# A change to a kernel

A Trainium2 kernel in Tile. Each change is traced through the code before it is run; then its result is given, and at the end why.

## The inputs

From the reference program:

~~~python
D_MODEL = 1024
BATCH = 1
SEQ = 512
DEPTH = 2
DA_HEADS = 4
DA_QK_DIM = 64
DA_V_DIM = 2 * DA_QK_DIM
DA_ROT_DIM = DA_QK_DIM // 4
ROPE_THETA = 500000.0
Q_BLOCK = 128
RET_HEADS = 4
RET_QK_DIM = 32
RET_V_DIM = 2 * RET_QK_DIM
RET_THETA = 10000.0
RET_CHUNK = 128
POOL_GROUPS = 4
POOL_DIM = 64
POOL_WINDOWS = (2, 4, 8, 16)
DA_WIDTH = DA_HEADS * DA_V_DIM
RET_WIDTH = RET_HEADS * RET_V_DIM
POOL_WIDTH = POOL_GROUPS * POOL_DIM
MIX_WIDTH = DA_WIDTH + RET_WIDTH + POOL_WIDTH
SPLIT_SIZES = (DA_HEADS * 2 * DA_QK_DIM, DA_HEADS * 2 * DA_QK_DIM, DA_WIDTH,
               RET_HEADS * RET_QK_DIM, RET_HEADS * RET_QK_DIM, RET_WIDTH, RET_WIDTH,
               POOL_WIDTH)
IN_WIDTH = 2560
D_FF = 2816
CONV_WIDTH = 3
EPS = 1e-6
HEAD_DIM = 64
N_HEADS_TOTAL = D_MODEL // HEAD_DIM
N_SB_HEADS = N_HEADS_TOTAL // 4
DIL_GROUPS = ((128, 1), (512, 4), (2048, 16))
N_DIL_GROUPS = len(DIL_GROUPS)
HEADS_PER_GROUP = (N_HEADS_TOTAL - N_SB_HEADS) // N_DIL_GROUPS
def setup_inputs(seed=0):
    out = dict(first_inputs(seed))
    for name, value in second_inputs(seed + 1).items():
        if name != "x":
            out[name + "_2"] = value
    return out
def setup_inputs(seed=0):
    import zlib
    import numpy as np
    out = dict(_drawn_inputs(seed))
    spreads = {}
    factors = {'norm_ffn1_2': 4.159, 'norm_mix_2': 3.731, 'norm_ffn2_2': 4.237}
    for name, (base, spread) in spreads.items():
        noise = np.random.default_rng([zlib.crc32(name.encode()), seed]).standard_normal(out[name].shape)
        drawn = base * np.exp(spread * noise) if base else spread * noise
        out[name] = __import__('jax').numpy.asarray(drawn.astype(out[name].dtype))
    for name, factor in factors.items():
        out[name] = (out[name] * factor).astype(out[name].dtype)
    return out
~~~

## The kernel

This version passes the check below. Parts that the changes do not touch are left out, as marked.

~~~python
import math
from contextlib import ExitStack
import ml_dtypes
import numpy as np
import concourse.bass as bass
import concourse.tile as tile
from concourse import mybir
from concourse._compat import with_exitstack
F32 = mybir.dt.float32
F32R = mybir.dt.float32r
BF = mybir.dt.bfloat16
AF = mybir.ActivationFunctionType
OP = mybir.AluOpType
AX = mybir.AxisListType.X
L = 2
D = 1024
T = 512
NT = T // 128
KD = D // 128
FF = 2816
KF = FF // 128
EPS = 1e-6
NEG = -1e30
CHUNK = 1024
MM3 = 640
STAGES = [(kind, l) for l in range(L) for kind in ("mix1", "mlp1")]
STAGES += [(kind, l) for l in range(L) for kind in ("ffn1", "mix2", "ffn2")]
N_CHUNKS = {"mix1": 20 + 8, "mlp1": 2 * KF + KF, "ffn1": 3 * KF, "ffn2": 3 * KF, "mix2": 40 + 4 + 8}
class Stream:
    def __init__(self, nc, raw_pool, split_pool, n_raw, n_split):
        self.nc, self.raw_pool, self.split_pool = nc, raw_pool, split_pool
        self.n_raw, self.n_split = n_raw, n_split
        self.specs, self.raw, self.parts = [], {}, {}
        self.loaded = self.split = self.taken = 0
        self.done = set()
        self.oldest = 0
    def load_ahead(self):
        while self.loaded < len(self.specs) and self.loaded - self.split < self.n_raw:
            t = self.raw_pool.tile([128, CHUNK], F32, name="wraw")
            self.nc.sync.dma_start(t, self.specs[self.loaded])
            self.raw[self.loaded] = t
            self.loaded += 1
    def split_ahead(self):
        while self.split < len(self.specs) and self.split - self.oldest < self.n_split:
            self.load_ahead()
            t = self.raw.pop(self.split)
            hi = self.split_pool.tile([128, CHUNK], F32R, name="whi")
            lo = self.split_pool.tile([128, CHUNK], F32R, name="wlo")
            self.nc.scalar.activation(hi, t, AF.Copy)
            self.nc.vector.tensor_sub(lo, t, hi.bitcast(F32))
            self.parts[self.split] = (hi, lo)
            self.split += 1
            self.load_ahead()
    def take(self):
        i = self.taken
        self.taken += 1
        self.split_ahead()
        return i, self.parts[i]
    def release(self, i):
        self.done.add(i)
        del self.parts[i]
        while self.oldest in self.done:
            self.done.remove(self.oldest)
            self.oldest += 1
        self.split_ahead()
class Block:
    def __init__(self, tc, ctx, a, out):
        self.tc, self.nc, self.a, self.out = tc, tc.nc, a, out
        pool = lambda name, bufs=1, **kw: ctx.enter_context(tc.tile_pool(name=name, bufs=bufs, **kw))
        self.const = pool("const")
        self.keep = pool("keep")
        self.small = pool("small", 4)
        self.gains = pool("gains", 2)
        self.sq = pool("sq", 1)
        raw, parts = pool("wraw", 3), pool("wparts", 4)
        self.psum = pool("psum", 4, space=bass.MemoryType.PSUM)
        ctx.enter_context(tc.manual_schedule())
        self.st = Stream(self.nc, raw, parts, 3, 4)
        self.bg, self.credit = [], 0.0
        self.pending, self.clock = [], 0.0
        self.dense_tag = "a"
    def tick(self, ns):
        self.clock += ns
        while self.pending and self.pending[0][0] <= self.clock:
            self.pending.pop(0)[1]()
        self.credit += ns
        while self.bg and self.credit > 0:
            try:
                self.credit -= next(self.bg[0])
            except StopIteration:
                self.bg.pop(0)
        if not self.bg:
            self.credit = min(self.credit, 0.0)
    def drain(self):
        while self.bg:
            for _ in self.bg.pop(0):
                pass
        self.credit = 0.0
    def bank(self, tag, name):
        return self.psum.tile([128, 512], F32, name=name, tag=tag)
    def flip(self):
        self.dense_tag = "b" if self.dense_tag == "a" else "a"
    def split_to(self, hi, lo, src, copy_from=None):
        self.nc.scalar.activation(hi, src, AF.Copy)
        self.nc.vector.tensor_sub(lo, src, hi.bitcast(F32))
    def rstd(self, out, ss, n):
        w = ss.shape[-1]
        self.nc.gpsimd.tensor_scalar(out, ss, 1.0 / n, EPS, op0=OP.mult, op1=OP.add)
        self.nc.gpsimd.tensor_tensor(out, out, self.mhalf[:, :w], op=OP.pow)
    def load_gain(self, src):
        g = self.gains.tile([128, D], F32, name="gain")
        self.nc.sync.dma_start(g, bass.AP(tensor=src.tensor, offset=src.offset, ap=[[0, 128], [1, D]]))
        return g
    def mm3a(self, ps, w, h, first, last):
        mm = self.nc.tensor.matmul
        mm(ps, w[0], h[0], start=first, stop=False)
        mm(ps, w[0], h[1], start=False, stop=False)
        mm(ps, w[1], h[0], start=False, stop=last)
    def mm3b(self, ps, h, w, first, last):
        mm = self.nc.tensor.matmul
        mm(ps, h[0], w[0], start=first, stop=False)
        mm(ps, h[0], w[1], start=False, stop=False)
        mm(ps, h[1], w[0], start=False, stop=last)
    def square_sum(self, acc, src, scale=1.0):
        s = self.sq.tile([128, 512], BF, name="sqs")
        self.nc.scalar.activation(s, src, AF.Square, scale=scale, accum_out=acc)
    def x_ready(self, t, n, ss):
        self.square_sum(ss[:, n:n + 1], self.X[:, t, n * 512:(n + 1) * 512])
    def new_h(self):
        self.H = (self.keep.tile([128, KD, T], F32R, name="h_hi"), self.keep.tile([128, KD, T], F32R, name="h_lo"))
    def scaled_rows(self, t, ss, gain):
        nc = self.nc
        r = self.small.tile([128, 2], F32, name="rs")
        nc.gpsimd.tensor_add(r[:, 0:1], ss[:, 0:1], ss[:, 1:2])
        self.rstd(r[:, 1:2], r[:, 0:1], D)
        parts = []
        for n in range(2):
            xn = self.small.tile([128, 512], F32, name="xn", bufs=4)
            nc.vector.scalar_tensor_tensor(xn, self.X[:, t, n * 512:(n + 1) * 512], r[:, 1:2],
                                           gain[:, n * 512:(n + 1) * 512], op0=OP.mult, op1=OP.mult)
            parts.append(xn)
        return parts
    def to_h(self, t, parts, tag):
        nc = self.nc
        for n in range(2):
            p = self.psum.tile([128, 4, 128], F32, name="ph", tag=tag)
            for j in range(4):
                nc.tensor.transpose(p[:, j, :], parts[n][:, j * 128:(j + 1) * 128], self.ident)
            hi = self.H[0][:, 4 * n:4 * n + 4, t * 128:(t + 1) * 128]
            lo = self.H[1][:, 4 * n:4 * n + 4, t * 128:(t + 1) * 128]
            self.split_to(hi, lo, p)
    def flush(self, n):
        while self.pending and n > 0:
            self.pending.pop(0)[1]()
            n -= 1
    def fm(self, evacs, halves=False):
        tag = self.dense_tag
        blocks = []
        groups = [evacs] if halves else [[e] for e in evacs]
        for group in groups:
            got = []
            for e in group:
                if not halves:
                    got.append((self.st.take(), self.bank(tag, "pa"), e))
            if halves:
                for h in range(2):
                    self.flush(2 if h == 0 else 4)
                    for j, e in enumerate(group):
                        if h == 0:
                            got.append((self.st.take(), self.bank(tag, "pa"), e))
                        (i, w), ps, _ = got[j]
                        c = slice(h * 256, (h + 1) * 256)
                        self.fm_block(ps, w, c, 256)
                        if h == 1:
                            self.st.release(i)
                            got[j][2](ps)
            else:
                for (i, w), ps, e in got:
                    self.fm_block(ps, w, slice(0, 512), 512)
                    self.st.release(i)
                    e(ps)
    def fm_block(self, ps, w, c, n):
        for k in range(KD):
            wk = [x[:, k * 128:(k + 1) * 128] for x in w]
            self.mm3a(ps[:, c], wk, [x[:, k, c] for x in self.H], k == 0, k == KD - 1)
            self.tick(MM3 * n / 512)
    def tm(self, nk, width, rows, evac, tag, tail=0):
        per = CHUNK // width
        n_chunks = nk // per
        head = max(0, n_chunks - tail)
        ps = [self.psum.tile([128, width], F32, name="pb", tag=tag) for _ in range(NT)]
        def one(w, k, t):
            j = k % per
            wk = [x[:, j * width:(j + 1) * width] for x in w]
            self.mm3b(ps[t], rows(k, t), wk, k == 0, k == nk - 1)
            self.tick(MM3 * width / 512)
        for c in range(head):
            i, w = self.st.take()
            for k in range(c * per, (c + 1) * per):
                for t in range(NT):
                    one(w, k, t)
            self.st.release(i)
        if head == n_chunks:
            for t in range(NT):
                evac(t, ps[t])
            return
        got = [self.st.take() for _ in range(head, n_chunks)]
        for t in range(NT):
            for c, (i, w) in enumerate(got):
                for k in range((head + c) * per, (head + c + 1) * per):
                    one(w, k, t)
                if t == NT - 1:
                    self.st.release(i)
            evac(t, ps[t])
    def finish(self, nk, rows, gain, scale=None, post=None, final=False):
        nc = self.nc
        first, last = self.dense_tag, ("b" if self.dense_tag == "a" else "a")
        ss = [self.small.tile([128, 2], F32, name=f"ss{t}", tag="ss", bufs=8) for t in range(NT)]
        if post is not None:
            y0 = [None] * NT
            ys = [self.small.tile([128, 4], F32, name=f"ys{t}", tag="ss", bufs=8) for t in range(NT)]
        def part0(t, ps):
            if post is None:
                x = self.X[:, t, :512]
                nc.vector.scalar_tensor_tensor(x, ps, scale, x, op0=OP.mult, op1=OP.add)
                self.x_ready(t, 0, ss[t])
            else:
                y0[t] = ps
                self.square_sum(ys[t][:, 0:1], ps)
        def part1(t, ps):
            if post is None:
                x = self.X[:, t, 512:]
                nc.vector.scalar_tensor_tensor(x, ps, scale, x, op0=OP.mult, op1=OP.add)
            else:
                self.square_sum(ys[t][:, 1:2], ps)
                nc.gpsimd.tensor_add(ys[t][:, 2:3], ys[t][:, 0:1], ys[t][:, 1:2])
                self.rstd(ys[t][:, 3:4], ys[t][:, 2:3], D)
                for n, src in ((0, y0[t]), (1, ps)):
                    x = self.X[:, t, n * 512:(n + 1) * 512]
                    z = self.phase.tile([128, 512], F32, name="z", tag=self.z_tag[0], bufs=self.z_tag[1])
                    nc.vector.scalar_tensor_tensor(z, src, ys[t][:, 3:4], post[:, n * 512:(n + 1) * 512],
                                                   op0=OP.mult, op1=OP.mult)
                    nc.vector.tensor_add(x, x, z)
                    if n == 0:
                        self.x_ready(t, 0, ss[t])
            self.x_ready(t, 1, ss[t])
            parts = self.scaled_rows(t, ss[t], gain)
            if final:
                for n in range(2):
                    nc.sync.dma_start(self.out[0, t * 128:(t + 1) * 128, n * 512:(n + 1) * 512], parts[n])
            else:
                self.pending.append((self.clock + 7000, lambda: self.to_h(t, parts, first)))
        self.tm(nk, 512, rows, part0, first, tail=2)
        if not final:
            self.new_h()
        self.tm(nk, 512, rows, part1, last, tail=4)
        self.dense_tag = last
    def begin(self, gain):
        nc = self.nc
        self.new_h()
        for t in range(NT):
            nc.sync.dma_start(self.X[:, t], self.a["x"][0, t * 128:(t + 1) * 128])
        rows = {}
        def chain(t):
            ss = self.small.tile([128, 2], F32, name="ss", tag="ss", bufs=8)
            for n in range(2):
                self.x_ready(t, n, ss)
            rows[t] = self.scaled_rows(t, ss, gain)
        def turn(t):
            self.to_h(t, rows.pop(t), "b")
            if t + 2 < NT:
                chain(t + 2)
        chain(0)
        chain(1)
        self.pending = [(math.inf, lambda t=t: turn(t)) for t in range(NT)]
    def mlp(self, conv, next_gain, final, post=None):
        nc = self.nc
        hid = (self.phase.tile([128, KF, T], F32R, name="hid_hi"), self.phase.tile([128, KF, T], F32R, name="hid_lo"))
        acts = {}
        def put(f, h):
            nc.scalar.activation(hid[0][:, f], h, AF.Copy)
            nc.vector.tensor_sub(hid[1][:, f], h, hid[0][:, f].bitcast(F32))
        def swiglu(i, ps):
            f, up = divmod(i, 2)
            if not up:
                g = self.phase.tile([128, 512], F32, name="act", bufs=3)
                nc.scalar.activation(g, ps, AF.Silu)
                acts[f] = g
            else:
                g = acts.pop(f)
                nc.vector.tensor_mul(g, g, ps)
                put(f, g)
        def conv_gelu(i, ps):
            f, val = divmod(i, 2)
            cw, cb = conv
            c = self.phase.tile([128, 512], F32, name="cv", tag="act", bufs=3)
            nc.scalar.activation(c, ps, AF.Identity, bias=cb[:, i:i + 1], scale=cw[:, 2, i:i + 1])
            for j, s in ((1, 1), (0, 2)):
                nc.vector.scalar_tensor_tensor(c[:, s:], ps[:, :T - s], cw[:, j, i:i + 1], c[:, s:],
                                               op0=OP.mult, op1=OP.add)
            if not val:
                nc.scalar.activation(c, c, AF.Gelu_apprx_tanh)
                acts[f] = c
            else:
                g = acts.pop(f)
                nc.gpsimd.tensor_mul(g, g, c)
                put(f, g)
        e = [lambda ps, i=i: (conv_gelu if conv else swiglu)(i, ps) for i in range(2 * KF)]
        self.fm(e[:4], halves=True)
        self.fm(e[4:])
        self.flip()
        rows = lambda k, t: [x[:, k, t * 128:(t + 1) * 128] for x in hid]
        self.finish(KF, rows, next_gain, scale=0.5, post=post, final=final)
    def mlp1(self, l, next_gain, final):
        nc, a = self.nc, self.a
        cw = self.phase.tile([128, 3, 2 * KF], F32, name="cw")
        cb = self.phase.tile([128, 2 * KF], F32, name="cb")
        nc.sync.dma_start(cw, a["conv_w"][l])
        nc.sync.dma_start(cb, a["conv_b"][l])
        post = self.load_gain(a["norm_mlp_post"][l])
        self.z_tag = ("act", 3)
        self.mlp((cw, cb), next_gain, final, post)
    def ffn(self, l, next_gain, final):
        self.mlp(None, next_gain, final)
    def scratch(self, name):
        return self.phase.tile([128, 512], F32, name=name, tag="scr", bufs=self.n_scr)
    def rope(self, out, ps, mask, cos, sin):
        nc = self.nc
        sh = self.scratch("sh")
        nc.vector.stream_shuffle(sh, ps, mask)
        nc.vector.tensor_mul(out, ps, cos)
        nc.gpsimd.tensor_mul(sh, sh, sin)
        nc.gpsimd.tensor_add(out, out, sh)
    ROPE16 = [i ^ 8 if i < 16 else i for i in range(32)]
    ROPE32 = [i ^ 16 for i in range(32)]
    def fm_parts(self, tag, bufs):
        return [self.phase.tile([128, T], F32R, name=f"{tag}_{s}", tag=tag, bufs=bufs) for s in ("hi", "lo")]
    def load_masks(self):
        self.bg_tag = "b" if self.dense_tag == "a" else "a"
        w = sum(n for _, n in BF_CONSTS)
        t = self.phase.tile([128, w], BF, name="masks")
        self.nc.sync.dma_start(t, self.a["c_bf"])
        at = 0
        for name, width in BF_CONSTS:
            setattr(self, name, t[:, at:at + width])
            at += width
    def mix1(self, l, next_gain, final):
        nc, a, ph = self.nc, self.a, self.phase
        self.n_scr = 10
        self.z_tag = ("scr", 10)
        lam_init = 0.8 - 0.6 * math.exp(-0.3 * l)
        load = nc.sync.dma_start
        self.load_masks()
        rope_da = ph.tile([128, 2, T], F32, name="rope_da", tag="rope")
        load(rope_da, a["c_rope16"])
        lams = ph.tile([128, 4, 64], F32, name="lams")
        for j, name in enumerate(("lambda_q1", "lambda_k1", "lambda_q2", "lambda_k2")):
            s = a[name][l]
            load(lams[:, j], bass.AP(tensor=s.tensor, offset=s.offset, ap=[[0, 128], [1, 64]]))
        cols = ph.tile([128, 8], F32, name="cols")
        load(cols, a["mix_cols"][l])
        pw = ph.tile([128, 2, 64], F32, name="pw")
        load(pw, a["pool_w"][l])
        band = ph.tile([128, 2, 4, 128], F32, name="band")
        load(band, a["c_band"])
        bprev = ph.tile([128, 4, 16], F32, name="bprev")
        load(bprev, a["c_bprev"])
        decay = ph.tile([128, 4, T], F32, name="decay")
        load(decay, a["c_decay"])
        post = self.load_gain(a["norm_mix_post"][l])
        lam = ph.tile([128, 8], F32, name="lam")
        nc.vector.tensor_mul(lams[:, 0], lams[:, 0], lams[:, 1])
        nc.vector.tensor_mul(lams[:, 2], lams[:, 2], lams[:, 3])
        nc.vector.reduce_sum(lam[:, 0:1], lams[:, 0], axis=AX)
        nc.vector.reduce_sum(lam[:, 1:2], lams[:, 2], axis=AX)
        nc.scalar.activation(lam[:, 2:4], lam[:, 0:2], AF.Exp)
        nc.vector.tensor_sub(lam[:, 4:5], lam[:, 3:4], lam[:, 2:3])
        nc.vector.tensor_scalar(lam[:, 5:6], lam[:, 4:5], -lam_init, None, op0=OP.add)
        neglam = lam[:, 5:6]
        nc.vector.tensor_scalar(cols[:, 0:1], cols[:, 0:1], 1.0 - lam_init, None, op0=OP.mult)
        fm = {}
        mix_da = [self.fm_parts("mda", 8) for _ in range(4)]
        v_da = ph.tile([128, NT, 512], F32, name="v_da", tag="v_da")
        vg = ph.tile([128, NT, 512], F32, name="vg")
        u = ph.tile([128, NT, 256], F32, name="u")
        def to_fm(name, mask, tab):
            def evac(ps):
                fm[name] = ph.tile([128, T], F32, name="fm" + name, tag="fm", bufs=10)
                self.rope(fm[name], ps, mask, tab()[:, 0], tab()[:, 1])
            return evac
        def to_tm(dst):
            def evac(t, ps):
                nc.scalar.activation(dst[:, t], ps, AF.Copy)
            return evac
        h_rows = lambda k, t: [x[:, k, t * 128:(t + 1) * 128] for x in self.H]
        da = lambda n: to_fm(n, self.ROPE16, lambda: rope_da)
        self.fm([da("q0"), da("k0"), da("q1"), da("k1")], halves=True)
        self.tm(KD, 512, h_rows, to_tm(v_da), self.dense_tag)
        fm_order = (("q2", "k2"), ("q3", "k3"))
        self.bg.append(self.diff_attention(fm, v_da, neglam, cols[:, 0:1], mix_da))
        for q, k in fm_order:
            self.fm([da(q), da(k)])
        rope_r = ph.tile([128, 2, T], F32, name="rope_r", tag="rope")
        load(rope_r, a["c_rope32"])
        ret = lambda n: to_fm(n, self.ROPE32, lambda: rope_r)
        self.fm([ret("qr"), ret("kr")])
        self.tm(KD, 512, h_rows, to_tm(vg), self.dense_tag)
        self.tm(KD, 256, h_rows, to_tm(u), self.dense_tag)
        self.drain()
        mix_rp = [self.fm_parts("fm", 10) for _ in range(4)]
        self.bg.append(self.retention(fm, vg, decay, cols[:, 2:4], mix_rp))
        self.bg.append(self.pooling(u, band, bprev, pw, cols[:, 4:6], mix_rp))
        self.drain()
        def rows(k, t):
            c = slice(t * 128, (t + 1) * 128)
            return [x[:, c] for x in (mix_da[k] if k < 4 else mix_rp[k - 4])]
        self.finish(KD, rows, next_gain, post=post, final=final)
    def diff_attention(self, fm, v, neglam, gcol, mix):
        nc = self.nc
        units = [(h, t) for h in range(4) for t in range(NT)]
        e, at, rec, o = {}, {}, {}, {}
        def scores(h, t):
            n = 128 * (t + 1)
            q, k = fm[f"q{h}"], fm[f"k{h}"]
            if t == 0:
                rec[h] = self.small.tile([128, NT, 2], F32, name="rec", bufs=3)
            st = self.small.tile([128, 8], F32, name="st")
            es = []
            for m in range(2):
                p = slice(64 * m, 64 * m + 64)
                ps = self.bank(self.bg_tag, "psc")
                d = ps[:, n - 128:n]
                nc.tensor.matmul(d, self.ident_bf, self.causal_qk, start=True, stop=False, skip_group_check=True)
                nc.tensor.matmul(ps[:, :n], q[p, n - 128:n], k[p, :n], start=False, stop=True, skip_group_check=True)
                nc.vector.reduce_max(st[:, m:m + 1], ps[:, :n], axis=AX, negate=True)
                es.append((ps, self.scratch("e")))
            nc.vector.tensor_scalar(st[:, 2:4], st[:, 0:2], 0.125, None, op0=OP.mult)
            for m in range(2):
                ps, x = es[m]
                nc.scalar.activation(x[:, :n], ps[:, :n], AF.Exp, bias=st[:, 2 + m:3 + m], scale=0.125,
                                     accum_out=st[:, 4 + m:5 + m])
            r = rec[h][:, t]
            nc.vector.reciprocal(r, st[:, 4:6])
            nc.vector.scalar_tensor_tensor(st[:, 6:7], r[:, 1:2], st[:, 4:5], neglam, op0=OP.mult, op1=OP.mult)
            x0, x1 = es[0][1], es[1][1]
            nc.vector.scalar_tensor_tensor(x0[:, :n], x1[:, :n], st[:, 6:7], x0[:, :n], op0=OP.mult, op1=OP.add)
            e[h, t] = x0
        def turn(h, t):
            n = 128 * (t + 1)
            x = e.pop((h, t))
            ps = self.bank(self.bg_tag, "pat")
            for b in range(t + 1):
                nc.tensor.transpose(ps[:, b * 128:(b + 1) * 128], x[:, b * 128:(b + 1) * 128], self.ident)
            y = self.scratch("at")
            nc.scalar.activation(y[:, :n], ps[:, :n], AF.Copy)
            at[h, t] = y
        def values(h, t):
            y = at.pop((h, t))
            if t == 0:
                o[h] = self.psum.tile([128, NT, 128], F32, name="po", tag=self.bg_tag)
            for b in range(t + 1):
                nc.tensor.matmul(o[h][:, t], y[:, b * 128:(b + 1) * 128], v[:, b, h * 128:(h + 1) * 128],
                                 start=b == 0, stop=b == t)
        def norm(h):
            x = self.scratch("on").rearrange("p (t d) -> p t d", t=NT)
            nc.vector.tensor_mul(x, o.pop(h), rec[h][:, :, 0:1].to_broadcast([128, NT, 128]))
            s = self.scratch("osq").rearrange("p (t d) -> p t d", t=NT)
            nc.gpsimd.tensor_mul(s, x, x)
            ms = self.small.tile([128, 2, NT], F32, name="oms")
            nc.vector.reduce_sum(ms[:, 0], s, axis=AX)
            self.rstd(ms[:, 1], ms[:, 0], 128)
            nc.gpsimd.tensor_mul(x, x, ms[:, 1, :, None].to_broadcast([128, NT, 128]))
            return x
        def store(h, x):
            ps = self.bank(self.bg_tag, "pot")
            for t in range(NT):
                nc.tensor.transpose(ps[:, t * 128:(t + 1) * 128], x[:, t], self.ident)
            self.split_scaled(mix[h], ps, gcol)
        normed = {}
        for i in range(len(units) + 4):
            if i < len(units):
                scores(*units[i])
                yield 1500
            if 1 <= i <= len(units):
                turn(*units[i - 1])
                yield 1500
# ... lines 487 to 497 left out
    def split_scaled(self, dst, ps, col):
        nc = self.nc
        nc.scalar.activation(dst[0], ps, AF.Identity, bias=0.0, scale=col)
        nc.vector.scalar_tensor_tensor(dst[1], ps, col, dst[0].bitcast(F32), op0=OP.mult, op1=OP.subtract)
    def retention(self, fm, vg, decay, gcols, mix):
# ... lines 503 to 505 left out
        o = [self.psum.tile([128, 2, 4, 64], F32, name=f"pr{j}", tag=self.bg_tag) for j in range(2)]
# ... lines 507 to 509 left out
        def scores(h, b):
            p = slice(32 * h, 32 * h + 32)
            n = T - 128 * b
            ps = self.bank(self.bg_tag, "prs")
            nc.tensor.matmul(ps[:, :n], k[p, b * 128:(b + 1) * 128], q[p, b * 128:], start=True, stop=True)
            x = self.scratch("sd")
            nc.vector.tensor_mul(x[:, :n], ps[:, :n], decay[:, h, :n])
            sd[h, b] = x
        def values(h, b):
            x = sd.pop((h, b))
            for t in range(b, NT):
                j = t // 2
                nc.tensor.matmul(o[j][:, t % 2, h], x[:, (t - b) * 128:(t - b + 1) * 128],
                                 vg[:, b, h * 64:(h + 1) * 64], start=j not in opened, stop=b == t,
                                 skip_group_check=True)
                opened.add(j)
# ... lines 526 to 532 left out
        for j in range(2):
            ps = o[j].rearrange("p t h d -> p (t h) d")
            st = self.small.tile([128, 4, 8], F32, name="rst", bufs=2)
# ... lines 536 to 587 left out
    def mix2(self, l, next_gain, final):
# ... lines 589 to 592 left out
        tri = ph.tile([128, 2, 128], F32, name="tri")
        load(tri, a["c_tri"])
        self.neg_tri, self.neg_ones = tri[:, 0], tri[:, 1]
        rope = ph.tile([128, 2, T], F32, name="rope")
        load(rope, a["c_rope16"])
        nc.scalar.preload_act_table_set("natural_log_exp_and_others")
        v = ph.tile([128, NT, 6, 3, 64], F32, name="v")
        nc.gpsimd.memset(v[:, :, :, 1], 1.0)
        v_sb = ph.tile([128, NT, 256], F32, name="v_sb")
        fm = {}
        new_fm = lambda name: ph.tile([128, T], F32, name="fm" + name, tag="fm", bufs=17)
        def dil(name):
            def evac(ps):
                fm[name] = new_fm(name)
                self.rope(fm[name], ps, self.ROPE16, rope[:, 0], rope[:, 1])
            return evac
        def plain(name, scale):
            def evac(ps):
                fm[name] = new_fm(name)
                nc.scalar.activation(fm[name], ps, AF.Copy, scale=scale)
            return evac
        def v_rows(g):
            def rows(k, t):
                return [self.tokens(x[:, k], g, t) for x in self.H]
            return rows
        def to_v(g):
            def evac(t, ps):
                nc.scalar.activation(v[:, t, 2 * g:2 * g + 2, 0::2], ps.rearrange("p (a b d) -> p a b d", a=2, b=2), AF.Copy)
            return evac
        def to_vsb(t, ps):
            nc.scalar.activation(v_sb[:, t], ps, AF.Copy)
        o_dil = (ph.tile([128, 2, T], F32R, name="od_hi"), ph.tile([128, 2, T], F32R, name="od_lo"))
        o_sb = (ph.tile([128, 2, T], F32R, name="os_hi"), ph.tile([128, 2, T], F32R, name="os_lo"))
# ... lines 626 to 659 left out
        rows = lambda k, t: [x[:, t * 128:(t + 1) * 128] for x in y[k]]
        self.finish(KD, rows, next_gain, scale=1.0, final=final)
    @staticmethod
    def tokens(x, g, t):
        return x[:, t::4] if g else x[:, t * 128:(t + 1) * 128]
    def dilated(self, half, fm, v, o_dil):
        nc = self.nc
        done = {}
        for s in range(2):
# ... lines 669 to 672 left out
            mx = self.small.tile([128, 3, 4], F32, name="mx", bufs=2)
# ... lines 674 to 676 left out
            ps = self.psum.tile([128, 2, 256], F32, name="pm0", tag=self.bg_tag)
# ... lines 678 to 681 left out
            ps = self.psum.tile([128, 3, 128], F32, name="pm1", tag=self.bg_tag)
# ... lines 683 to 689 left out
            for g, mask in ((1, self.causal_qk), (2, self.resid_qk)):
                ps = self.psum.tile([128, 4, 128], F32, name="pm2", tag=self.bg_tag)
# ... lines 692 to 707 left out
            for c in ((0, 1), (2, 3)):
                def fill(c=c):
                    w = [256, 256] if c[0] == 0 else [256, 128]
                    ps = self.bank(self.bg_tag, "pst")
                    off, segs = 0, []
                    for j, b in enumerate(c):
                        mm(ps[:, off:off + w[j]], self.ident_bf, self.window_kq[:, :w[j]], j == 0)
                        segs.append((off, w[j], b))
                        off += w[j]
                    for off_, n, b in segs:
# ... lines 718 to 721 left out
                    nc.scalar.activation(x[:, :off], x[:, :off], AF.Exp, scale=0.125)
                    return [(x[:, o_:o_ + n], b, 0, slice(b * 128, b * 128 + n)) for o_, n, b in segs]
                tiles.append(fill)
            for g, mask in ((1, self.causal_kq), (2, self.resid_kq)):
                def fill(g=g, mask=mask):
                    ps = self.psum.tile([128, 4, 128], F32, name="pst", tag=self.bg_tag)
                    mm(ps, self.ident_bf, mask[:, None, :].to_broadcast([128, 4, 128]), True)
                    for t in range(NT):
                        mm(ps[:, t], self.tokens(k[g], g, t), self.tokens(q[g], g, t), False)
                    x = self.scratch("es").rearrange("p (t i) -> p t i", t=4)
                    nc.vector.tensor_sub(x, ps, m.rearrange("p (i t) -> p t i", t=4))
                    nc.scalar.activation(x, x, AF.Exp, scale=0.125)
                    return [(x[:, t], t, g, None) for t in range(NT)]
                tiles.append(fill)
            po = self.bank(self.bg_tag, "pod")
            first = True
            queue = []
            for i in range(len(tiles) + 1):
                if i < len(tiles):
                    queue.append(tiles[i]())
                    yield 1500
                if i >= 1:
                    for x, t, g, cols in queue.pop(0):
                        lhsT = v[:, t, 2 * g + half, s:s + 2].rearrange("p a d -> p (a d)")
                        dst = po[:, cols] if g == 0 else self.tokens(po, g, t)
                        mm(dst, lhsT, x, first)
                        first = False
                    yield 1200
            done[s] = po
# ... lines 751 to 753 left out
            lo, hi = slice(0, 64), slice(64, 128)
            nc.vector.tensor_copy(den[p], po[hi if s == 0 else lo])
            nc.scalar.activation(num[p], po[p], AF.Copy)
            yield 600
# ... lines 758 to 761 left out
    def stick(self, fm, v, o_sb):
        nc = self.nc
        mm = lambda out, lhsT, rhs, first: nc.tensor.matmul(out, lhsT, rhs, start=first, stop=True,
                                                            skip_group_check=True)
        for h in range(4):
            c, s = divmod(h, 2)
# ... lines 768 to 775 left out
            for b in range(NT):
# ... lines 777 to 780 left out
                nc.scalar.activation(x[:, :n], x[:, :n], AF.Ln, bias=1.0)
                nc.vector.scalar_tensor_tensor(x[:, :n], z[b], 0.0, x[:, :n], op0=OP.max, op1=OP.add)
                sp.append(x[:, :n])
            yield 7000
            for b in range(NT):
# ... lines 786 to 789 left out
            for b in range(NT):
                n = T - 128 * b
                x = self.scratch("sw")
                nc.scalar.activation(x[:, :n], z[b], AF.Exp)
                w.append(x[:, :n])
            yield 5000
            if s == 0:
# ... lines 797 to 802 left out
GAIN = {"mix1": "norm_mix_pre", "mlp1": "norm_mlp_pre", "ffn1": "norm_ffn1_2", "mix2": "norm_mix_2", "ffn2": "norm_ffn2_2"}
@with_exitstack
def body(ctx, tc, a, out, stages):
    nc = tc.nc
    B = Block(tc, ctx, a, out)
    for kind, l in stages:
        B.st.specs += [a["w_" + kind][l, i] for i in range(N_CHUNKS[kind])]
    B.ident = B.const.tile([128, 128], F32, name="ident")
    nc.sync.dma_start(B.ident, a["c_ident"])
    B.mhalf = B.const.tile([128, 8], F32, name="mhalf")
    nc.vector.memset(B.mhalf, -0.5)
    B.X = B.const.tile([128, NT, D], F32, name="X")
    gains = [a[GAIN[kind]][l] for kind, l in stages] + [a["norm_final_2"]]
    B.begin(B.load_gain(gains[0]))
    for i, (kind, l) in enumerate(stages):
        with tc.tile_pool(name=f"ph{i}", bufs=1) as B.phase:
            gain = B.load_gain(gains[i + 1])
            f = B.ffn if kind in ("ffn1", "ffn2") else getattr(B, kind)
            f(l, gain, i == len(stages) - 1)
BF_CONSTS = [("ident_bf", 128), ("causal_qk", 128), ("resid_qk", 128), ("window_qk", 256),
             ("causal_kq", 128), ("resid_kq", 128), ("window_kq", 256), ("strict_kq", 128)]
def constants():
    c = {}
    i = np.arange(128)
    c["c_ident"] = np.eye(128, dtype=np.float32)
    q, k = i[:, None], i[None, :]
    masked = lambda ok: np.where(ok, 0.0, NEG)
    causal = masked(k <= q)
    resid = masked((k <= q) & (k % 4 == q % 4))
    window = np.concatenate([masked(k >= q), causal], axis=1)
    window_t = np.concatenate([causal.T, masked(k >= q).T], axis=1)
    strict_t = masked(k < q).T
    c["c_bf"] = np.concatenate([np.eye(128), causal, resid, window, causal.T, resid.T, window_t, strict_t],
                               axis=1).astype(ml_dtypes.bfloat16)
    c["c_tri"] = np.stack([-(q >= k).astype(np.float32), -np.ones((128, 128), np.float32)], axis=1)
    def rope(head, rot, theta):
        half = rot // 2
        inv = np.float32(theta) ** (-np.arange(0, rot, 2, dtype=np.float32) / np.float32(rot))
        ang = (np.arange(T, dtype=np.float32)[None, :] * inv.astype(np.float32)[:, None]).astype(np.float32)
        cos, sin = np.cos(ang.astype(np.float64)), np.sin(ang.astype(np.float64))
        tab = np.zeros((128, 2, T))
        tab[:, 0] = 1.0
        for p in range(128):
            d = p % head
            if d < rot:
                tab[p, 0] = cos[d % half]
                tab[p, 1] = -sin[d % half] if d < half else sin[d % half]
        return tab.astype(np.float32)
    c["c_rope16"] = rope(64, 16, 500000.0)
    c["c_rope32"] = rope(32, 32, 10000.0)
    log_g = np.log(1.0 - 2.0 ** (-5.0 - np.arange(4)))
    diff = np.arange(T)[None, :] - i[:, None]
    dec = np.where(diff >= 0, np.exp(np.maximum(diff, 0) * log_g[:, None, None]), 0.0) * 32 ** -0.5
    c["c_decay"] = np.ascontiguousarray(dec.transpose(1, 0, 2)).astype(np.float32)
    band = np.zeros((128, 2, 4, 128))
    prev = np.zeros((128, 4, 16))
    for g, w in enumerate((2, 4, 8, 16)):
        for first in range(2):
            for t in range(128):
                n = min(t + 1, w) if first == 0 else w
                band[max(0, t - w + 1):t + 1, first, g, t] = 1.0 / n
                band[t, first, g, t] -= 1.0
        for t in range(w - 1):
            prev[128 + t - w + 1:, g, t] = 1.0 / w
    c["c_band"], c["c_bprev"] = band.astype(np.float32), prev.astype(np.float32)
    return c
def tiles_a(w):
    n = w.shape[2] // 128
    return w.reshape(L, KD, 128, n, 128).transpose(0, 3, 2, 1, 4).reshape(L, n, 128, CHUNK)
def tiles_b(w, width):
    per = CHUNK // width
    k, n = w.shape[1] // (128 * per), w.shape[2] // width
    return w.reshape(L, k, per, 128, n, width).transpose(0, 4, 1, 3, 2, 5).reshape(L, n * k, 128, CHUNK)
def arrange(inp):
    a = {}
    for name in ("x", "norm_mix_pre", "norm_mix_post", "lambda_q1", "lambda_k1", "lambda_q2", "lambda_k2",
                 "norm_mlp_pre", "norm_mlp_post", "norm_ffn1_2", "norm_mix_2", "norm_ffn2_2", "norm_final_2"):
        a[name] = np.ascontiguousarray(inp[name])
    w = inp["w_in"]
    fa, order = tiles_a(w), []
    for h in (0, 1):
        order += [fa[:, h:h + 1], fa[:, 4 + h:5 + h]]
    order.append(tiles_b(w[:, :, 1024:1536], 512))
    for h in (2, 3):
        order += [fa[:, h:h + 1], fa[:, 4 + h:5 + h]]
    order += [fa[:, 12:14], tiles_b(w[:, :, 1792:2304], 512), tiles_b(w[:, :, 2304:], 256)]
    a["w_mix1"] = np.concatenate(order + [tiles_b(inp["w_out"], 512)], axis=1)
    def pairs(g, u):
        return np.stack([tiles_a(g), tiles_a(u)], axis=2).reshape(L, 2 * KF, 128, CHUNK)
    up = inp["w_up"]
    a["w_mlp1"] = np.concatenate([pairs(up[:, :, :FF], up[:, :, FF:]), tiles_b(inp["w_down"], 512)], axis=1)
# ... lines 894 to 897 left out
    fa, order = tiles_a(w), []
    take = lambda n: order.append(fa[:, n:n + 1])
    for n in (0, 2, 4, 6, 8, 10):
        take(n)
    order += [tiles_b(w[:, :, 1536 + 256 * g:1792 + 256 * g], 256) for g in range(3)]
    for n in (1, 3, 5, 7, 9, 11, 18, 19, 20, 21):
        take(n)
    order.append(tiles_b(w[:, :, 2816:3072], 256))
    for n in range(24, 40):
        take(n)
    both = np.stack([inp["w_proj_dil_2"], inp["w_proj_sb_2"]], axis=1).reshape(L, 2, 2, 128, 4, 2, 128)
    order.append(both.transpose(0, 4, 3, 5, 1, 2, 6).reshape(L, 4, 128, CHUNK))
    a["w_mix2"] = np.concatenate(order + [tiles_b(inp["w_out_2"], 512)], axis=1)
    cw = inp["conv_w"].reshape(L, 3, 2, KF, 128).transpose(0, 4, 1, 3, 2)
# ... lines 912 to 920 left out
    a.update(constants())
    return a
def kernel(**inputs):
    import concourse.bacc as bacc
    from concourse.bass_utils import run_bass_kernel_spmd
    arrays = arrange({k: np.asarray(v) for k, v in inputs.items()})
    nc = bacc.Bacc("TRN2", target_bir_lowering=False, num_devices=1)
    a = {name: nc.dram_tensor(name, x.shape, mybir.dt.from_np(x.dtype), kind="ExternalInput").ap()
         for name, x in arrays.items()}
    out = nc.dram_tensor("out", (1, T, D), F32, kind="ExternalOutput").ap()
    with tile.TileContext(nc) as tc:
        body(tc, a, out, STAGES)
    r = run_bass_kernel_spmd(nc, [arrays], core_ids=[0])
    return r.results[0]["out"]
~~~

## The check

Each version is built for the chip and then run in the instruction-level simulator with its race detector on. The run must end, and the outputs must be finite and agree with the reference within bounds. A version can fail by a data race, a semaphore race, a deadlock, NaN or inf, wrong values, a read of memory that it has not written, or a refusal by the build. The simulator fills memory that was never written with NaN and refuses most reads of bytes that still belong to an earlier tile. Tile gives a tile its slot at its first write; tiles of one tag take their slots in the order in which the code first writes them, while other ready work may be reordered; a deadlock over slots is found when the kernel is built. The race detector takes semaphore waits and drains, with what follows from them, as order. Queue order serves between TensorE's matmuls and transposes, except in the row-tile case below; on another engine it does not order a compute instruction's write after an earlier compute instruction's read, whatever the distance. It also counts as data races, when nothing orders them, two engines on one PSUM bank and 32-partition quadrant, reads included; two matmuls from different row tiles of one tiling mode into one bank and quadrant; and two Pool instructions in which different Q7 cores both read or both write the same 16 partitions, the cores being counted from each operand's start partition. A wait on an engine's compute instruction covers its earlier compute instructions. Most reads of SBUF or PSUM bytes last written under another tensor's name are refused, padding included.

## Change 1, to the kernel above

~~~diff
--- before.py
+++ after.py
@@ -82,7 +82,7 @@
     def tick(self, ns):
         self.clock += ns
         while self.pending and self.pending[0][0] <= self.clock:
-            self.pending.pop(0)[1]()
+            self.pending.pop(0)[2]()
         self.credit += ns
         while self.bg and self.credit > 0:
             try:
@@ -128,16 +128,17 @@
         self.square_sum(ss[:, n:n + 1], self.X[:, t, n * 512:(n + 1) * 512])
     def new_h(self):
         self.H = (self.keep.tile([128, KD, T], F32R, name="h_hi"), self.keep.tile([128, KD, T], F32R, name="h_lo"))
-    def scaled_rows(self, t, ss, gain):
-        nc = self.nc
+    def x_rstd(self, ss):
         r = self.small.tile([128, 2], F32, name="rs")
-        nc.gpsimd.tensor_add(r[:, 0:1], ss[:, 0:1], ss[:, 1:2])
+        self.nc.gpsimd.tensor_add(r[:, 0:1], ss[:, 0:1], ss[:, 1:2])
         self.rstd(r[:, 1:2], r[:, 0:1], D)
+        return r[:, 1:2]
+    def scaled_rows(self, t, r, gain):
         parts = []
         for n in range(2):
             xn = self.small.tile([128, 512], F32, name="xn", bufs=4)
-            nc.vector.scalar_tensor_tensor(xn, self.X[:, t, n * 512:(n + 1) * 512], r[:, 1:2],
-                                           gain[:, n * 512:(n + 1) * 512], op0=OP.mult, op1=OP.mult)
+            self.nc.vector.scalar_tensor_tensor(xn, self.X[:, t, n * 512:(n + 1) * 512], r,
+                                                gain[:, n * 512:(n + 1) * 512], op0=OP.mult, op1=OP.mult)
             parts.append(xn)
         return parts
     def to_h(self, t, parts, tag):
@@ -149,10 +150,15 @@
             hi = self.H[0][:, 4 * n:4 * n + 4, t * 128:(t + 1) * 128]
             lo = self.H[1][:, 4 * n:4 * n + 4, t * 128:(t + 1) * 128]
             self.split_to(hi, lo, p)
-    def flush(self, n):
-        while self.pending and n > 0:
-            self.pending.pop(0)[1]()
-            n -= 1
+    def later(self, ns, t, f):
+        self.pending.append((self.clock + ns, t, f))
+        self.pending.sort(key=lambda x: x[0])
+    def flush(self, t):
+        while True:
+            i = next((i for i, x in enumerate(self.pending) if x[1] <= t), None)
+            if i is None:
+                return
+            self.pending.pop(i)[2]()
     def fm(self, evacs, halves=False):
         tag = self.dense_tag
         blocks = []
@@ -164,7 +170,7 @@
                     got.append((self.st.take(), self.bank(tag, "pa"), e))
             if halves:
                 for h in range(2):
-                    self.flush(2 if h == 0 else 4)
+                    self.flush(2 * h + 1)
                     for j, e in enumerate(group):
                         if h == 0:
                             got.append((self.st.take(), self.bank(tag, "pa"), e))
@@ -209,11 +215,15 @@
             for c, (i, w) in enumerate(got):
                 for k in range((head + c) * per, (head + c + 1) * per):
                     one(w, k, t)
-                if t == NT - 1:
+                if t == NT - 1 and c < 2:
                     self.st.release(i)
             evac(t, ps[t])
+        for i, w in got[2:]:
+            self.st.release(i)
     def finish(self, nk, rows, gain, scale=None, post=None, final=False):
         nc = self.nc
+        gain = self.load_gain(gain)
+        post = post if post is None else self.load_gain(post)
         first, last = self.dense_tag, ("b" if self.dense_tag == "a" else "a")
         ss = [self.small.tile([128, 2], F32, name=f"ss{t}", tag="ss", bufs=8) for t in range(NT)]
         if post is not None:
@@ -231,30 +241,39 @@
             if post is None:
                 x = self.X[:, t, 512:]
                 nc.vector.scalar_tensor_tensor(x, ps, scale, x, op0=OP.mult, op1=OP.add)
-            else:
-                self.square_sum(ys[t][:, 1:2], ps)
-                nc.gpsimd.tensor_add(ys[t][:, 2:3], ys[t][:, 0:1], ys[t][:, 1:2])
-                self.rstd(ys[t][:, 3:4], ys[t][:, 2:3], D)
+                normed(t)
+                return
+            self.square_sum(ys[t][:, 1:2], ps)
+            nc.gpsimd.tensor_add(ys[t][:, 2:3], ys[t][:, 0:1], ys[t][:, 1:2])
+            self.rstd(ys[t][:, 3:4], ys[t][:, 2:3], D)
+            def add():
                 for n, src in ((0, y0[t]), (1, ps)):
                     x = self.X[:, t, n * 512:(n + 1) * 512]
-                    z = self.phase.tile([128, 512], F32, name="z", tag=self.z_tag[0], bufs=self.z_tag[1])
-                    nc.vector.scalar_tensor_tensor(z, src, ys[t][:, 3:4], post[:, n * 512:(n + 1) * 512],
+                    nc.vector.scalar_tensor_tensor(src, src, ys[t][:, 3:4], post[:, n * 512:(n + 1) * 512],
                                                    op0=OP.mult, op1=OP.mult)
-                    nc.vector.tensor_add(x, x, z)
+                    nc.vector.tensor_add(x, x, src)
                     if n == 0:
                         self.x_ready(t, 0, ss[t])
+                normed(t)
+            self.later(1600, t, add)
+        def normed(t):
             self.x_ready(t, 1, ss[t])
-            parts = self.scaled_rows(t, ss[t], gain)
-            if final:
-                for n in range(2):
-                    nc.sync.dma_start(self.out[0, t * 128:(t + 1) * 128, n * 512:(n + 1) * 512], parts[n])
-            else:
-                self.pending.append((self.clock + 7000, lambda: self.to_h(t, parts, first)))
+            r = self.x_rstd(ss[t])
+            def rows_of_h():
+                parts = self.scaled_rows(t, r, gain)
+                if final:
+                    for n in range(2):
+                        nc.sync.dma_start(self.out[0, t * 128:(t + 1) * 128, n * 512:(n + 1) * 512], parts[n])
+                else:
+                    self.later(1600, t, lambda: self.to_h(t, parts, first))
+            self.later(1800, t, rows_of_h)
         self.tm(nk, 512, rows, part0, first, tail=2)
         if not final:
             self.new_h()
         self.tm(nk, 512, rows, part1, last, tail=4)
         self.dense_tag = last
+        if final:
+            self.flush(NT)
     def begin(self, gain):
         nc = self.nc
         self.new_h()
@@ -265,14 +284,15 @@
             ss = self.small.tile([128, 2], F32, name="ss", tag="ss", bufs=8)
             for n in range(2):
                 self.x_ready(t, n, ss)
-            rows[t] = self.scaled_rows(t, ss, gain)
+            rows[t] = self.scaled_rows(t, self.x_rstd(ss), gain)
         def turn(t):
             self.to_h(t, rows.pop(t), "b")
             if t + 2 < NT:
                 chain(t + 2)
         chain(0)
         chain(1)
-        self.pending = [(math.inf, lambda t=t: turn(t)) for t in range(NT)]
+        for t in range(NT):
+            self.later(math.inf, t, lambda t=t: turn(t))
     def mlp(self, conv, next_gain, final, post=None):
         nc = self.nc
         hid = (self.phase.tile([128, KF, T], F32R, name="hid_hi"), self.phase.tile([128, KF, T], F32R, name="hid_lo"))
@@ -317,8 +337,7 @@
         cb = self.phase.tile([128, 2 * KF], F32, name="cb")
         nc.sync.dma_start(cw, a["conv_w"][l])
         nc.sync.dma_start(cb, a["conv_b"][l])
-        post = self.load_gain(a["norm_mlp_post"][l])
-        self.z_tag = ("act", 3)
+        post = a["norm_mlp_post"][l]
         self.mlp((cw, cb), next_gain, final, post)
     def ffn(self, l, next_gain, final):
         self.mlp(None, next_gain, final)
@@ -347,7 +366,6 @@
     def mix1(self, l, next_gain, final):
         nc, a, ph = self.nc, self.a, self.phase
         self.n_scr = 10
-        self.z_tag = ("scr", 10)
         lam_init = 0.8 - 0.6 * math.exp(-0.3 * l)
         load = nc.sync.dma_start
         self.load_masks()
@@ -367,7 +385,7 @@
         load(bprev, a["c_bprev"])
         decay = ph.tile([128, 4, T], F32, name="decay")
         load(decay, a["c_decay"])
-        post = self.load_gain(a["norm_mix_post"][l])
+        post = a["norm_mix_post"][l]
         lam = ph.tile([128, 8], F32, name="lam")
         nc.vector.tensor_mul(lams[:, 0], lams[:, 0], lams[:, 1])
         nc.vector.tensor_mul(lams[:, 2], lams[:, 2], lams[:, 3])
@@ -816,9 +834,8 @@
     B.begin(B.load_gain(gains[0]))
     for i, (kind, l) in enumerate(stages):
         with tc.tile_pool(name=f"ph{i}", bufs=1) as B.phase:
-            gain = B.load_gain(gains[i + 1])
             f = B.ffn if kind in ("ffn1", "ffn2") else getattr(B, kind)
-            f(l, gain, i == len(stages) - 1)
+            f(l, gains[i + 1], i == len(stages) - 1)
 BF_CONSTS = [("ident_bf", 128), ("causal_qk", 128), ("resid_qk", 128), ("window_qk", 256),
              ("causal_kq", 128), ("resid_kq", 128), ("window_kq", 256), ("strict_kq", 128)]
 def constants():
~~~

### Trace

1. The diff, hunk by hunk.
 - `tick`: calls element `[2]` of a pending entry.
 - `x_rstd` is split out of `scaled_rows`, which now takes `r`; tags `rs`, `xn`.
 - `later`, and `flush(t)` by row index instead of count.
 - `fm`: `flush(2 * h + 1)`.
 - `tm`: chunks `got[2:]` are released after the last `evac`.
 - `finish`: loads `gain` and `post` itself (tag `gain`, 2 slots).
 - `part1`: `add` is deferred by 1600 and scales PSUM in place; tile `z` is gone.
 - `normed`: `rows_of_h` is deferred by 1800 and `to_h` by 1600; a final `flush(NT)` is added.
 - `begin`: entries go through `later(math.inf, ...)`.
 - `mlp1`, `mix1`, `body`: pass DRAM APs instead of gain tiles; `z_tag` is removed.

2. Do all printed users of `pending` agree on the tuple? `later` appends `(clock, t, f)`; `tick` and `flush` both call `[2]`. The sort uses only the first field, so lambdas are never compared, and `clock + inf` stays inf with a stable order. Agreed.

3. Is H complete before it is read in the first stage? `flush(1)` finds turn(0), then turn(1): `to_h(0)`, chain(2), `to_h(1)`, chain(3). Pass h=0 reads columns 0 to 255, which are rows t=0 and 1. `flush(3)` then runs turn(2) and turn(3) before columns 256 to 511 are read. Ticks never fire the inf entries. `xn` has 4 slots: chains 0 and 1 fill them, and chain(2) follows the transposes of row 0 in the code, so its slots come from earlier instructions. H is written before its reads.

4. Later stages, with a post norm. In the second `tm` with tail=4, each row takes 8 k-steps of 640, which is 5120. Count from evac(0) at 0. `add(0)` is due at 1600 and fires at tick 1920. `rows_of_h(0)` is due at 3720 and fires at 3840. `to_h(0)` is due at 5440 and fires at 5760. evac(1) is at 5120, and `add(1)` fires at 7040.
 At the end C, evac(2) was at C-5120, so `to_h(2)` is due at C+320 and `add(3)` at C+1600. Rows 0 and 1 are finished, so `flush(1)` finds nothing missing. Pass h=0 has four blocks of 8 ticks of 320, 10240 in all. Inside it fire `to_h(2)`, `add(3)`, `rows_of_h(3)` and `to_h(3)`; `flush(3)` would catch any remainder, follow-ups included, because its loop searches again after each call. H columns of rows 2 and 3 are therefore written before pass h=1.

5. Without post: `normed(3)` runs at C, `rows_of_h(3)` is due at C+1800, and `to_h(3)` comes after it, again inside pass h=0 or by `flush(3)`. The start of mix2 is left out. No changed line is in it.

6. PSUM slots of tag `first`: can `to_h(0)` deadlock? Four slots hold y0[0..3]. At 5760 only `add(0)` has been written, so one slot is free, while y0[1] to y0[3] wait for later adds. Tile p for n=0 takes the free slot. Tile p for n=1 needs another. The code writes the split of n=0 (`activation`, `tensor_sub`) before the transposes of n=1, so that slot's release depends only on earlier instructions.
 If slots had to go round in strict order, p for n=1 would wait for `add(1)`, which sits behind the split of n=1 on VectorE, and that would be a cycle. But a tile gets its slot at its first write from the free slots, so the slot of n=0 serves again. No cycle follows. `to_h(1)` fires after `add(1)`, with two slots free.

7. PSUM slots of tag `last`: the next `fm` allocates four "pa" banks there. At C, ps[0..2] have had their adds; ps[3] is held until the tick at C+1600. The h=0 loop takes one bank per block: at C, C+2560, C+5120 and C+7680. Only the fourth needs the slot of ps[3], and its last reader is by then in the code. Closed.

8. Are the in-place operands legal? `scalar_tensor_tensor(src, src, ys, post)` has one PSUM tensor input, `post` and the scalar lie in SBUF, and the output is fp32 in PSUM. `tensor_add(x, x, src)` has one PSUM input too. The Trainium skill's page on PSUM allows VectorE 4-byte writes there and at most one PSUM tensor input. Input and output coincide exactly, and a PSUM operand rules out the two-port mode whose split order harms shifted overlap. ScalarE's `square_sum` reads of `y0[t]` and `ps` come earlier on the same tiles; Tile orders the write after them, and the add after the write. Each of these tiles is a whole bank, so PE work on other rows stays in other banks.

9. Small tiles. `rs`: four slots, four rows, each read by its `rows_of_h` before the next finish. Tag `ss`: 4 ss plus 4 ys are 8 slots; the readers from the preceding finish are emitted in the following fm, before the next `part0` writes. `xn`: rows t and t+1 use at most two pairs, and `to_h(t)` at 5760 comes before `rows_of_h(t+1)` at 8960. In the final flush every `rows_of_h` is followed by its own output DMAs, with nothing waiting on later work.

10. Gains. Stage 0: the `begin` tile takes slot one, `gain` takes slot two, and `post` waits for the `begin` tile, whose readers are chains 0 to 3, all emitted in the halves fm. At the next finish both old tiles have had their last reads emitted. The loads sit on the SP queue behind weight loads, whose slots depend on splits already written (`loaded - split < n_raw`). `gains[i + 1]` and `norm_mlp_post[l]` carry `tensor` and `offset`, as `load_gain` needs. No cycle appears.

11. Phase pools: deferred `add` and `rows_of_h` run after their stage's pool closes. They touch X, `small`, `gains` and PSUM only; the removed `z` was the phase tile. X rows are next read in the next finish, after all adds.

12. Weight release. With tail=2, `got[2:]` is empty and both chunks are released in the loop. With tail=4, c=0 and 1 are released in the loop and the other two after it. Four held chunks match `n_split` 4, and `oldest` still advances in order. Every chunk is released exactly once.

13. Final: ffn2 has `post` None, so `flush(NT)` drains rows 0 to 3 to the output DMAs inside the phase. Nothing is left pending.

14. Weighing: no fault was followed to a failure. The riskiest new access is the second transpose bank of `to_h(0)` while y0[1] to y0[3] are live; it closes on `self.split_to(hi, lo, p)`, which frees the first bank before the second is first written. Next is the in-place PSUM scaling, which is legal and ordered. The forecast is a pass, with leftover risk in slot handling and in the unseen mix2 lines.

Verdict before the run: it passes the check (chance of passing: 85 in 100).

### Result

The version passed the check.

## Why change 1 passed

A near version deadlocked:

~~~text
DeadlockException: Deadlock detected!
Tile gain_4739 (needed by I-4740, InstDMACopy from kernel.py::112) is waiting for a slot of tag 'gain' (without tag= or offset=, a tile's tag is its name) of pool 'gains' (bufs=2); all of that tag's slots are held by gain_2167, gain_2173.
If the tiles on a line above must be live at the same time, raise bufs= for their tag or give some of them another tag.
  line 950, in kernel: with tile.TileContext(nc) as tc:
~~~

From that version to this one (the hunks that bear on the fault; 2 others are left out):

~~~diff
--- before.py
+++ after.py
@@ -223,4 +223,6 @@
     def finish(self, nk, rows, gain, scale=None, post=None, final=False):
         nc = self.nc
+        gain = self.load_gain(gain)
+        post = post if post is None else self.load_gain(post)
         first, last = self.dense_tag, ("b" if self.dense_tag == "a" else "a")
         ss = [self.small.tile([128, 2], F32, name=f"ss{t}", tag="ss", bufs=8) for t in range(NT)]
@@ -337,6 +338,5 @@
         nc.sync.dma_start(cw, a["conv_w"][l])
         nc.sync.dma_start(cb, a["conv_b"][l])
-        post = self.load_gain(a["norm_mlp_post"][l])
-        self.z_tag = ("act", 3)
+        post = a["norm_mlp_post"][l]
         self.mlp((cw, cb), next_gain, final, post)
     def ffn(self, l, next_gain, final):
@@ -387,5 +386,5 @@
         decay = ph.tile([128, 4, T], F32, name="decay")
         load(decay, a["c_decay"])
-        post = self.load_gain(a["norm_mix_post"][l])
+        post = a["norm_mix_post"][l]
         lam = ph.tile([128, 8], F32, name="lam")
         nc.vector.tensor_mul(lams[:, 0], lams[:, 0], lams[:, 1])
@@ -836,7 +835,6 @@
     for i, (kind, l) in enumerate(stages):
         with tc.tile_pool(name=f"ph{i}", bufs=1) as B.phase:
-            gain = B.load_gain(gains[i + 1])
             f = B.ffn if kind in ("ffn1", "ffn2") else getattr(B, kind)
-            f(l, gain, i == len(stages) - 1)
+            f(l, gains[i + 1], i == len(stages) - 1)
 BF_CONSTS = [("ident_bf", 128), ("causal_qk", 128), ("resid_qk", 128), ("window_qk", 256),
              ("causal_kq", 128), ("resid_kq", 128), ("window_kq", 256), ("strict_kq", 128)]
~~~

The easiest place to break is the `gains` pool, which has 2 slots. The change defers the last readers: `add` (reads `post`) and `rows_of_h` (reads `gain`) of row 3 are now issued inside the next stage. A gain load at the top of that stage would want a slot that those readers still hold.

`gain = self.load_gain(gain)` inside `finish` keeps it right. By then the next stage's `fm` has issued every deferred reader (for `mix2`, whose start is left out, this is inferred), and no gain load stands at a stage's start.

The near version loaded at stage start: `gain = B.load_gain(gains[i + 1])`. Its message says gain_4739 waits while gain_2167 and gain_2173 hold both slots. The holders' spacing fits `mlp1` (gain, then cw and cb, then post), so the waiter is likely the second `mix1`'s gain.

The likely cycle: that DMA blocks the `nc.sync` queue, so the later `load(lams[:, j], ...)` cannot run. VectorE's `nc.vector.tensor_mul(lams[:, 0], ...)` waits for it, and row 3's deferred `scalar_tensor_tensor` stands behind that multiply. VectorE's strict FIFO is stated by the Trainium skill's TensorE page; the slot wait comes from the message, the issue order from the code.

In the original kernel those readers were issued inside `part1`, before the stage ended.

On a chip. No chip run of this version is shown, and a pass in the simulator leaves that open.

The trace in hindsight. Step 10 decided it: "At the next finish both old tiles have had their last reads emitted" is the reason that holds. It never considered the `lams` multiply on VectorE, nor what a load at stage start would do, and step 14 named a transpose bank as the riskiest access instead.

Step 13 is false: "`flush(NT)` drains rows 0 to 3". Without post, `rows_of_h(t)` is due 1800 after its evac and fires at 1920, before the next evac at 5120, so only row 3 remains for the flush.

Two smaller statements are false without changing the verdict. Step 10 says that chains 0 to 3 are "all emitted in the halves fm", but `begin` itself emits chains 0 and 1. Step 11 says that the deferred code touches "X, `small`, `gains` and PSUM only", but `square_sum` also writes a tile of the `sq` pool and `rstd` reads `mhalf`; neither is a phase tile.

The timings in steps 4, 6 and 7 recount correctly. The pass settles, for the build and simulator, the slot doubts of steps 6 and 7 and the in-place PSUM scaling of step 8. Step 5 left the start of mix2 open because its lines are left out.

To carry over. When a change defers a tile's last readers into the next stage, check every load of that tag issued before them, and whether an engine the readers need first waits on a DMA queued behind that load.
